# A change to a kernel

A Trainium2 kernel in raw Bass. Each change is traced through the code before it is run; then its result is given, and at the end why.

## The inputs

From the reference program:

~~~python
D_MODEL = 1024
BATCH = 1
SEQ = 1024
DEPTH = 1
DEC_BATCH = 1
DEC_SEQ = 64
PAST_LEN = 128
CHUNK = 64
HEAD_DIM = 64
MIX_WIDTH = D_MODEL
W_A = MIX_WIDTH // 2
W_B = MIX_WIDTH - W_A
H_A = W_A // HEAD_DIM
H_B = W_B // HEAD_DIM
N_PREV_CHUNKS = 8
BAND_CHUNKS = N_PREV_CHUNKS + 1
BAND_PAST = N_PREV_CHUNKS * CHUNK
REL_CLIP = 128
N_REL = 2 * REL_CLIP + 1
Q_BLOCK = 128
N_GROUPS = 4
EXPERTS_PER_GROUP = 8
N_EXPERTS = N_GROUPS * EXPERTS_PER_GROUP
TOP_K_IN_GROUP = 2
D_EXPERT = D_MODEL // 4
IN_COLS = 3 * W_A + H_A + 3 * W_B
SPLITS = (W_A, 2 * W_A, 3 * W_A, 3 * W_A + H_A, 3 * W_A + H_A + W_B, 3 * W_A + H_A + 2 * W_B)
N_MOD = 6
RMS_EPS = 1e-6
ATTN_SCALE = HEAD_DIM ** -0.5
FORGET_BIAS_INIT = 3.0
kernel_name = 'hymba_fox_chunkband_hmoe_stream_step'
~~~

The reference program's inputs, by name, type and shape:

~~~text
x_prompt: float32 [1, 1024, 1024]
x_sample: float32 [1, 64, 1024]
cache_k_a: float32 [1, 1, 128, 8, 64]
cache_v_a: float32 [1, 1, 128, 8, 64]
cache_logf_a: float32 [1, 1, 128, 8]
cache_k_b: float32 [1, 1, 128, 8, 64]
cache_v_b: float32 [1, 1, 128, 8, 64]
c_prompt: float32 [1, 1024]
c_sample: float32 [1, 1024]
w_ada: float32 [1, 1024, 6144]
b_ada: float32 [1, 6144]
norm_mix: float32 [1, 1024]
norm_ffn: float32 [1, 1024]
w_in: float32 [1, 1024, 3080]
b_fgate: float32 [1, 8]
rel_bias: float32 [1, 8, 257]
onorm_a: float32 [1, 512]
onorm_b: float32 [1, 512]
w_out: float32 [1, 1024, 1024]
w_router_group: float32 [1, 1024, 4]
b_router_group: float32 [1, 4]
w_router_expert: float32 [1, 1024, 32]
b_router_expert: float32 [1, 32]
w_gate: float32 [1, 32, 1024, 256]
w_up: float32 [1, 32, 1024, 256]
w_down: float32 [1, 32, 256, 1024]
norm_final: float32 [1024]
~~~

## The kernel

This version passes the check below. Parts that the changes do not touch are left out, as marked.

~~~python
from contextlib import ExitStack
import concourse.bass as bass
from concourse import mybir
F32 = mybir.dt.float32
F32R = mybir.dt.float32r
I32 = mybir.dt.int32
ALU = mybir.AluOpType
ACT = mybir.ActivationFunctionType
AX = mybir.AxisListType
P = 128
D = 1024
NC = D // P
SEQ, DEC, PAST = 1024, 64, 128
NT = SEQ // P
# ... lines 15 to 44 left out
K_ID, K_ONES = 0, P
# ... lines 46 to 81 left out
class Scope:
# ... lines 83 to 85 left out
    def sb(self, name, shape, dt=F32):
        return self.ctx.enter_context(self.nc.sbuf_tensor(f"{self.name}_{name}_sb", shape, dt))
    def ps(self, name, shape, dt=F32):
        return self.ctx.enter_context(self.nc.psum_tensor(f"{self.name}_{name}_ps", shape, dt))
    def sem(self, name):
        self.sems.append(self.ctx.enter_context(self.nc.semaphore(f"{self.name}_{name}_sem")))
# ... lines 92 to 95 left out
    def __call__(self, ins, wait=True):
# ... lines 97 to 100 left out
def build(nc, a, o):
    with ExitStack() as ctx:
# ... lines 103 to 106 left out
        rows_all = keep.sb("rows_all", [P, NT + 1, D])
# ... lines 108 to 110 left out
        k = dict(
            waited=waited,
            consts=consts, vecs=vecs, mod=mod, rows_all=rows_all,
# ... lines 114 to 178 left out
def modulate_in(nc, s, a, o, k, hT, w_split):
# ... lines 180 to 184 left out
    w_ada = [k["rows_all"][:, 4 * j:4 * j + 4, :].rearrange("p t (a n) -> p (t a) n", a=2) for j in range(2)]
    w_ada += [s.sb("w_ada", [P, NC, D // 2])[:, :, :]]
    far = k["rows_all"][:, NT, :].bitcast(I32)
# ... lines 188 to 223 left out
    def _(sp):
# ... lines 225 to 262 left out
    def _(pool):
# ... lines 264 to 279 left out
    def _(act):
# ... lines 281 to 347 left out
    def _(pe):
        ident = consts[:, K_ID:K_ID + P]
# ... lines 350 to 360 left out
        def transpose_x(t):
# ... lines 362 to 366 left out
            for c in range(NC):
                ins = pe.transpose(xT_ps[j][:, c, 0:r], x[0:r, t, c * P:(c + 1) * P], ident[0:r, 0:r])
# ... lines 369 to 418 left out
    def _(dve):
# ... lines 420 to 501 left out
def attention(nc, s, a, o, k, hT, w_parts):
    consts, rows_all, vecs, mod = k["consts"], k["rows_all"], k["vecs"], k["mod"]
    ident = consts[:, K_ID:K_ID + P]
# ... lines 505 to 521 left out
    wo_raw, wo_hi = (rows_all[:, 0:NT, pair_columns(n)] for n in (ALL - 1, ALL - 2))
    gate_rows = rows_all[0:GATE_ROWS, NT, pair_columns(ALL - 1)]
# ... lines 524 to 530 left out
    def late_w(n):
        j = W_HOME[n]
        return rows_all[:, 4 * j:4 * j + 4, :].rearrange("p t (a n) -> p (t a) n", a=2)
# ... lines 534 to 606 left out
    def _(sp):
# ... lines 608 to 639 left out
        def store(n, name, rows, stored):
            sp.wait_ge(pT_out, turn["rows", n, PIECES.index((K if name == "k" else V, 2))] + 1)
            t0 = NT - o["k_b_prompt"].shape[0] // P if banded(n) else 0
            dst = o[f"{name}_{group(n)}_prompt"][:, columns(n)]
            sp.dma_start(dst.rearrange("(t p) n -> p t n", p=P), rows[:, t0:NT, :]).then_inc(stored, 16)
            sp.dma_start(o[f"{name}_{group(n)}_sample"][:, columns(n)], rows[0:DEC, NT, :]).then_inc(stored, 16)
# ... lines 646 to 712 left out
    def _(pool):
# ... lines 714 to 731 left out
        def normalise(n, t0, t1):
# ... lines 733 to 736 left out
            for lo, hi in ((t0, min(t1, NT)), (max(t0, NT), t1)):
                if lo < hi:
                    r = rows_of(lo)
                    heads = rows_all[0:r, lo:hi, pair_columns(n)].rearrange("p t (h n) -> p t h n", n=HD)
# ... lines 741 to 770 left out
    def _(pe):
# ... lines 772 to 789 left out
        def to_rows(n, p):
# ... lines 791 to 795 left out
            for m in range(3):
                r = rows_of(3 * c + m)
                ins = pe.transpose(pT_ps[e % 2][0:r, m, :], exact[:, m * P:m * P + r], ident)
            ins.then_inc(pT_ready, 1)
        def cache_columns(n):
# ... lines 801 to 803 left out
            pe.transpose(pT_ps[e % 2][:, 0, :], cache_k[:, :], ident).then_inc(pT_ready, 1)
        def gate_columns():
# ... lines 806 to 808 left out
            pe.transpose(pT_ps[e % 2][0:GATE_ROWS, 0, :], mod[:, G1:G2 + 1, :, :].rearrange("p s c n -> p (s c n)"), ident)\
              .then_inc(pT_ready, 1)
        def scores(n, at):
            t, r, kb, wide, _ = tile(n, at)
# ... lines 813 to 838 left out
        def transpose(n, at, h):
            t, r, kb, _, u = tile(n, at)
            pe.wait_ge(exp_done, 2 * u + h + 1)
            for quad, (b0, b1) in enumerate(quads(n, at)):
                e = turn["probs", n, at, h, quad]
                pe.wait_ge(pT_out, e - 1)
                for b in range(b0, b1):
                    m = kb[b][1]
                    ins = pe.transpose(pT_ps[e % 2][0:m, b - b0, 0:r], probs[h][0:r, b * P:b * P + m], ident[0:r, 0:r])
                ins.then_inc(pT_ready, 1)
        def values(n, at):
            t, r, kb, _, u = tile(n, at)
# ... lines 851 to 856 left out
            for b, (_, m, vt) in enumerate(kb):
# ... lines 858 to 862 left out
        def back(n, at):
            t, r, _, _, u = tile(n, at)
            pe.wait_ge(oT_out, u + 1)
            pe.transpose(o_ps[0:r, P:2 * P], oT[:, 0:r], ident).then_inc(back_ready, 1)
        def logf_columns():
# ... lines 868 to 870 left out
            for t in range(TILES):
                r = rows_of(t)
                ins = pe.transpose(pT_ps[e % 2][0:r, 0, 8 * t:8 * t + 8], (z[:, t * P:t * P + P] if t < NT else z_end), ident[0:8, 0:8])
# ... lines 874 to 921 left out
    def _(dve):
# ... lines 923 to 980 left out
        def move_pT(n, at, h):
            t, r, kb, _, u = tile(n, at)
# ... lines 983 to 1036 left out
        for n in range(ALL):
            for at in range(TILES):
# ... lines 1039 to 1052 left out
                t, r, _, _, u = tile(n, at)
# ... lines 1054 to 1057 left out
    def _(act):
# ... lines 1059 to 1089 left out
        def columns_out(n, at):
            t, r, _, _, u = tile(n, at)
            act.wait_ge(o_ready, u + 1)
            act.activation(oT[:, 0:r], o_ps[:, 0:r], ACT.Copy).then_inc(oT_out, 1)
        def rows_out(n, at):
            t, r, _, _, u = tile(n, at)
# ... lines 1096 to 1101 left out
            for h in range(2):
                ins = act.activation(rows_all[0:r, t, first + HD * h:first + HD * h + HD],
# ... lines 1104 to 1106 left out
        def head_squares(n, at):
            t, r, _, _, u = tile(n, at)
# ... lines 1109 to 1116 left out
            for h in range(2):
                ins = act.activation(squares[0:r, h, :], rows_all[0:r, t, first + HD * h:first + HD * h + HD], ACT.Square,
# ... lines 1119 to 1163 left out
def mix_out(nc, s, a, o, k):
    consts, rows_all, route = k["consts"], k["rows_all"], k["route"]
    waited = k["waited"]
    ident = consts[:, K_ID:K_ID + P]
# ... lines 1168 to 1172 left out
    earlier = s.sb("earlier", [P, P])
# ... lines 1174 to 1186 left out
    before = s.sb("before", [P, NE])
# ... lines 1188 to 1221 left out
    def _(sp):
# ... lines 1223 to 1246 left out
    def _(pool):
# ... lines 1248 to 1259 left out
        for t in range(TILES):
            r = rows_of(t)
            if not late(t):
                pool.wait_ge(x_ld, 16 * (t + 1))
                pool.wait_ge(y_used, t + 1)
                pool.tensor_tensor(rows_all[0:r, t, :], y[0:r, :], x[0:r, :], ALU.add).then_inc(x1_done, 1)
# ... lines 1266 to 1276 left out
    def _(pe):
        def transpose_o(t):
# ... lines 1279 to 1281 left out
            for c in range(NC):
                ins = pe.transpose(oT_ps[:, c, 0:r], rows_all[0:r, t, c * P:(c + 1) * P], ident[0:r, 0:r])
# ... lines 1284 to 1297 left out
        def transpose_h(t):
# ... lines 1299 to 1302 left out
            for c in range(NC):
                ins = pe.transpose(h2T_ps[:, c, 0:r], h2[0:r, c * P:(c + 1) * P], ident[0:r, 0:r])
            ins.then_inc(h2T_ready, 1)
        def route(t):
            r, (_, g) = rows_of(t), group(t)
# ... lines 1308 to 1352 left out
        for m in range(2):
            lane = slice(BLOCK * m, BLOCK * m + BLOCK)
            pe.matmul(h2T_ps[lane, 0, 0:LOOK], cols[:, m:m + 1].to_broadcast([P, BLOCK]), ident[:, 0:LOOK],
                      start=True, stop=True)
        for m in range(2):
            pe.matmul(y_ps[0:1, m * LOOK:(m + 1) * LOOK], cols[:, 2 + m:3 + m], ident[:, 0:LOOK], start=True, stop=True)
        pe.matmul(y_ps[0:1, T_ROUNDS:T_ROUNDS + 1], cols[:, 4:5], ident[:, 0:1], start=True, stop=True)\
          .then_inc(table_ready, 1)
    @block.scalar
    def _(act):
# ... lines 1363 to 1384 left out
        def square(t):
# ... lines 1386 to 1389 left out
            act.activation(y[0:r, :], rows_all[0:r, t, :], ACT.Square, accum_out=ms[0:r, :]).then_inc(xsq_done, 1)
# ... lines 1391 to 1402 left out
    def _(dve):
# ... lines 1404 to 1408 left out
        def gated(t):
# ... lines 1410 to 1415 left out
            if late(t):
                dve.wait_ge(x_ld, 16 * (t + 1))
                dve.wait_ge(y_used, t + 1)
                dve.tensor_tensor(rows_all[0:r, t, :], y[0:r, :], x[0:r, :], ALU.add).then_inc(x1_done, 1)
# ... lines 1420 to 1423 left out
        def scale_h2(t):
# ... lines 1425 to 1429 left out
            dve.scalar_tensor_tensor(h2[0:r, :], rows_all[0:r, t, :], rstd[0:r, 0:1], a2[0:r, cond_of(t), :],
# ... lines 1431 to 1549 left out
def experts(nc, s, a, o, k):
# ... lines 1551 to 1553 left out
    ident = consts[:, K_ID:K_ID + P]
# ... lines 1555 to 1564 left out
    gu_all_ps = s.ps("gu", [P, 2, 512])
    gu_ps = [gu_all_ps[:, j, :] for j in range(2)]
# ... lines 1567 to 1569 left out
    rows_all = k["rows_all"]
# ... lines 1571 to 1573 left out
    sum_ps = [xT_ps[:, :, :].rearrange("p c n -> p (c n)"), gu_all_ps[:, :, :].rearrange("p c n -> p (c n)"), y_ps[:, :]]
# ... lines 1575 to 1619 left out
    def _(sp):
# ... lines 1621 to 1666 left out
    @block.gpsimd
    def _(pool):
        def listing(p):
            pool.indirect_dma_start(entry[:, p, :], None, k["lists"], bass.IndirectOffsetOnAxis(ap=at[:, p:p + 1], axis=0),
                                    bounds_check=LISTS - 1, oob_is_err=False).then_inc(listed[p % 4], 16)
        def gather(p):
            pool.wait_ge(listed[p % 4], 16 * (p // 4 + 1))
            pool.indirect_dma_start(x[p % 3][:, :], None, k["h2"], bass.IndirectOffsetOnAxis(ap=entry[:, p, 0:1], axis=0),
                                    bounds_check=TOK - 1, oob_is_err=False).then_inc(gathered[p % 3], 16)
        for p in range(3):
            listing(p)
        for j in range(3):
            pool.memset(x[j][:, :], 0.0).then_inc(x_zeroed, 1)
        pool.wait_ge(x_zeroed, 3)
        for p in range(3):
            gather(p)
        for p in range(3, 6):
            listing(p)
        pool.memset(half[:, :], -0.5).then_inc(half_set, 1)
        n = look(pool, T_ROUNDS, 0, 1, ROUNDS)
        def gather_ahead(p):
            pool.wait_ge(xT_ready, p - 2)
            gather(p)
        gather_ahead(3)
        listing(6)
        gather_ahead(4)
        def body(p, n):
            following(pool, p + 5, n, lambda: gather_ahead(p + 5))
            pool.wait_ge(y_out_act, p + 1)
            pool.wait_ge(y_out_dve, p + 1)
            pool.indirect_dma_start(k["yrows"], bass.IndirectOffsetOnAxis(ap=entry[:, p, 1:2], axis=0), y[p % 2][:, :], None,
                                    bounds_check=2 * TOK - 1, oob_is_err=False).then_inc(scattered[p % 2], 16)
            following(pool, p + 7, n, lambda: listing(p + 7))
        in_rounds(pool, n, body)
        pool.wait_ge(half_set, 1)
        for t in range(TILES):
            r = rows_of(t)
            pool.wait_ge(sq_done, t + 1)
            pool.tensor_scalar(ms[0:r, t:t + 1], ms[0:r, t:t + 1], 1.0 / D, EPS, ALU.mult, ALU.add).then_inc(ms_done, 1)
            pool.wait_ge(ms_done, t + 1)
            pool.tensor_tensor(rstd[0:r, t:t + 1], ms[0:r, t:t + 1], half[0:r, :], ALU.pow).then_inc(rstd_done, 1)
    @block.tensor
    def _(pe):
        def transpose_x(p):
            pe.wait_ge(gathered[p % 3], 16 * (p // 3 + 1))
            for c in range(NC):
                ins = pe.transpose(xT_ps[:, c, :], x[p % 3][:, c * P:(c + 1) * P], ident)
            ins.then_inc(xT_ready, 1)
        def gate_up(p):
            slot = look(pe, T_SLOT, p, 0, SLOTS - 1)
            need = look(pe, T_NEED, p, 1, NE)
            alone(pe, loaded, need, waited)
            pe.wait_ge(gu_ld[p % 3], 16 * (p // 3 + 1))
            pe.wait_ge(xT_out_act, p + 1)
            pe.wait_ge(xT_out_dve, p + 1)
            for c in range(NC):
                pe.matmul(gu_ps[p % 2][LANE[0], :], xT[:, c, LANE[0]],
                          a_gu[:, bass.ds(slot, 1), c, :].rearrange("p a n -> p (a n)"),
                          start=(c == 0), stop=(c == NC - 1))
                ins = pe.matmul(gu_ps[p % 2][LANE[1], :], xT[:, c, LANE[1]], b_gu[p % 3][:, c, :],
                                start=(c == 0), stop=(c == NC - 1))
            ins.then_inc(gu_ready, 1)
        def transpose_hidden(p):
            pe.wait_ge(hidden_done, p + 1)
            for c in range(2):
                ins = pe.transpose(hT_ps[:, c * P:(c + 1) * P], gate[:, c * P:(c + 1) * P], ident)
            ins.then_inc(hT_ready, 1)
        def down(p):
            slot = look(pe, T_SLOT, p, 0, SLOTS - 1)
            pe.wait_ge(dn_ld[p % 2], 16 * (p // 2 + 1))
            pe.wait_ge(hT_out, p + 1)
            if p:
                pe.wait_ge(y_out_act, p)
                pe.wait_ge(y_out_dve, p)
            for n in range(2):
                half = slice(512 * n, 512 * n + 512)
                for c in range(2):
                    pe.matmul(y_ps[LANE[0], half], hT[:, c, LANE[0]],
                              a_dn[:, bass.ds(slot, 1), c, half].rearrange("p a n -> p (a n)"),
                              start=(c == 0), stop=(c == 1))
# ... lines 1747 to 1757 stand in the diff
        transpose_x(1)
        def body(p, n):
            if p % 2 == 0:
                gate_up(p + 1)
                transpose_hidden(p)
                following(pe, p + 2, n, lambda: transpose_x(p + 2))
            elif p + 1 < STEPS:
                if p // 2 + 1 < SURE:
                    gate_up(p + 1)
                    transpose_hidden(p)
                    transpose_x(p + 2)
                else:
                    with pe.If(n > p // 2 + 1):
                        gate_up(p + 1)
                        transpose_hidden(p)
                        transpose_x(p + 2)
                    with pe.Else():
                        transpose_hidden(p)
            else:
# ... lines 1777 to 1782 stand in the diff
            if t >= 3:
                pe.wait_ge(gated, t - 2)
            for n in range(0, D, 512):
                pe.matmul(sum_ps[t % 3][0:r, n:n + 512], ident[0:r, 0:r], ya[0:r, t, n:n + 512], start=True, stop=False)
                ins = pe.matmul(sum_ps[t % 3][0:r, n:n + 512], ident[0:r, 0:r], yb[0:r, t, n:n + 512], start=False, stop=True)
            ins.then_inc(summed, 1)
    @block.scalar
    def _(act):
        def expert(p):
            return look(act, T_EXPERT, p, 0, NE - 1)
        def load_gu(p, ex):
            weights(act, ex, b_gu[p % 3][:, :, :], None, gu_ld[p % 3], None)
        def load_dn(p, ex):
            weights(act, ex, None, b_dn[p % 2][:, :, :], None, dn_ld[p % 2])
        def move_xT(p):
            act.wait_ge(xT_ready, p + 1)
            act.activation(xT[:, 0:4, :], xT_ps[:, 0:4, :], ACT.Copy).then_inc(xT_out_act, 1)
        def silu(p):
            act.wait_ge(gu_ready, p + 1)
            if p:
                act.wait_ge(hT_ready, p)
            act.activation(gate[:, :], gu_ps[p % 2][:, 0:DE], ACT.Silu).then_inc(gate_done, 1)
        held = {p: expert(p) for p in (1, 2)}
        load_gu(1, held[1])
        load_dn(1, held[1])
        move_xT(0)
        n = look(act, T_ROUNDS, 0, 1, ROUNDS)
        following(act, 2, n, lambda: load_gu(2, held[2]))
        silu(0)
        move_xT(1)
        def body(p, n):
            following(act, p + 3, n, lambda: load_gu(p + 3, expert(p + 3)))
            following(act, p + 2, n, lambda: move_xT(p + 2))
            if p % 2 == 0:
                silu(p + 1)
            else:
                following(act, p + 1, n, lambda: silu(p + 1))
            act.wait_ge(y_ready, p + 1)
            if p >= 2:
                act.wait_ge(scattered[p % 2], 16 * (p // 2))
            act.activation(y[p % 2][:, 0:512], y_ps[:, 0:512], ACT.Copy, scale=entry[:, p, 2:3].bitcast(F32))\
               .then_inc(y_out_act, 1)
            following(act, p + 2, n, lambda: load_dn(p + 2, expert(p + 2)))
        in_rounds(act, n, body)
        for t in range(TILES):
            r = rows_of(t)
            act.wait_ge(sq_done, t)
            act.wait_ge(x_done, t + 1)
            act.activation(squares[0:r, :], ya[0:r, t, :], ACT.Square, accum_out=ms[0:r, t:t + 1]).then_inc(sq_done, 1)
    @block.vector
    def _(dve):
        own = Own(dve, own_dve)
        blocks = nb[:, :, :].rearrange("p a n -> p (a n)")
        one = consts[:, K_ONES:K_ONES + 2 * NE]
        own(dve.tensor_scalar(some[:, :], blocks, 0.0, None, ALU.is_gt))
        own(dve.tensor_tensor(first[:, :], ended[:, :], blocks, ALU.subtract), wait=False)
        own(dve.tensor_tensor_scan(rank[:, :], one, some[:, :], 0.0, ALU.mult, ALU.add))
        own(dve.scalar_tensor_tensor(first[:, :], first[:, :], steps[:, 0:1], some[:, :], ALU.is_lt, ALU.mult))
        own(dve.tensor_reduce(cols[:, 4:5], first[:, :], AX.X, ALU.add), wait=False)
        own(dve.tensor_tensor(held[:, :], done[:, 0, :], some[:, :], ALU.mult))
        own(dve.tensor_reduce(count[:, :], held[:, :], AX.X, ALU.add))
        own(dve.scalar_tensor_tensor(cols[:, 1:2], count[:, :], 1.0, cols[:, 4:5], ALU.add, ALU.min))
        own(dve.tensor_scalar(count[:, :], cols[:, 1:2], -1.0, None, ALU.add))
        own(dve.tensor_scalar(ahead_i[:, :], count[:, :], 86.0, None, ALU.mult))
        own(dve.tensor_scalar(ahead_i[:, :], ahead_i[:, :], 8, None, ALU.logical_shift_right))
        own(dve.tensor_copy(over[:, :], ahead_i[:, :]))
        own(dve.scalar_tensor_tensor(cols[:, 0:1], over[:, :], -float(SLOTS), count[:, :], ALU.mult, ALU.add))
        own(dve.tensor_scalar(held[:, :], rank[:, :], index, None, ALU.is_le))
        own(dve.tensor_reduce(count[:, :], held[:, :], AX.X, ALU.add))
        own(dve.tensor_scalar(over[:, :], count[:, :], float(NE), -float(NE), ALU.is_ge, ALU.mult))
        own(dve.tensor_tensor(count[:, :], count[:, :], over[:, :], ALU.add))
        own(dve.tensor_scalar(cols[:, 2:3], count[:, :], float(NE - 1), None, ALU.min))
        own(dve.tensor_scalar(held[:, :], rank[:, :], -1.0, index, ALU.add, ALU.is_le))
        own(dve.tensor_tensor(held[:, :], held[:, :], blocks, ALU.mult))
        own(dve.tensor_reduce(count[:, :], held[:, :], AX.X, ALU.add))
        dve.tensor_tensor(cols[:, 3:4], count[:, :], steps[:, :], ALU.min).then_inc(cols_done, 1)
        dve.wait_ge(table_ready, 1)
        dve.tensor_copy(table[:, T_SLOT:T_ROUNDS], y_ps[0:1, 0:4 * LOOK + 1]).then_inc(table_set, 1)
        def move_xT(p):
            dve.wait_ge(xT_ready, p + 1)
# ... lines 1863 to 1883 left out
        def residual(t):
# ... lines 1885 to 1889 left out
            dve.tensor_tensor(out, out, rows_all[0:r, t, :], ALU.add).then_inc(x_done, 1)
# ... lines 1891 to 1981 left out
~~~

## The check

Each version is built for the chip and then run in the instruction-level simulator with its race detector on. The run must end, and the outputs must be finite and agree with the reference within bounds. A version can fail by a data race, a semaphore race, a deadlock, NaN or inf, wrong values, a read of memory that it has not written, or a refusal by the build. The simulator fills memory that was never written with NaN and refuses most reads of bytes that still belong to an earlier tile.

## Change 1, to the kernel above

~~~diff
--- before.py
+++ after.py
@@ -1747,11 +1747,16 @@
                     ins = pe.matmul(y_ps[LANE[1], half], hT[:, c, LANE[1]], b_dn[p % 2][:, c, half],
                                     start=(c == 0), stop=(c == 1))
             ins.then_inc(y_ready, 1)
+        def run_up(m):
+            for _ in range(m):
+                pe.matmul(gu_all_ps[:, 0, :], ident, rows_all[:, 0, 0:512], start=True, stop=True)
+        run_up(3)
         pe.wait_ge(cols_done, 1)
         for m in range(4):
             pe.matmul(y_ps[0:1, m * LOOK:(m + 1) * LOOK], cols[:, m:m + 1], ident[:, 0:LOOK], start=True, stop=True)
         pe.matmul(y_ps[0:1, 4 * LOOK:4 * LOOK + 1], cols[:, 4:5], ident[:, 0:1], start=True, stop=True)\
           .then_inc(table_ready, 1)
+        run_up(2)
         transpose_x(0)
         pe.wait_ge(table_set, 1)
         gate_up(0)
@@ -1777,6 +1782,7 @@
                 transpose_hidden(p)
             down(p)
         in_rounds(pe, look(pe, T_ROUNDS, 0, 1, ROUNDS), body)
+        run_up(12)
         for t in range(TILES):
             r = rows_of(t)
             pe.wait_ge(back[t], 32)
~~~

### Trace

1. The diff, hunk by hunk.
 - Hunk 1 defines `run_up(m)`: m matmuls into `gu_all_ps[:, 0, :]`, stationary `ident`, moving `rows_all[:, 0, 0:512]`, `start=True, stop=True`, no increment. `run_up(3)` comes before `pe.wait_ge(cols_done, 1)`.
 - Still in hunk 1, `run_up(2)` sits between the table matmuls and `transpose_x(0)`.
 - Hunk 2 puts `run_up(12)` after `in_rounds(...)` and before the `sum_ps` loop.
 - No semaphore, buffer or allocation changes.

2. Are the operands legal? `gu_all_ps` is `s.ps("gu", [P, 2, 512])`, F32 by default, so index 0 gives 512 × 4 = 2048 bytes. The Trainium skill's PSUM page limits one matmul output to one 2 KiB bank, which this fills if the tensor starts on a bank; `gu_ps[0]` already takes full-width matmuls as one output. `ident` is [128, 128] and the moving operand [128, 512], both in SBUF, giving [128, 512]. `rows_all` is F32 by the default of `keep.sb`; `ident` already pairs with it in `pe.transpose(oT_ps[:, c, 0:r], rows_all[...], ident[0:r, 0:r])`, and as stationary operand with `ya` in the sum loop. Legal.

3. Who wrote `rows_all[:, 0, 0:512]` before `run_up(3)`? In `mix_out`, tile 0 with r = 128 gets `tensor_tensor(rows_all[0:r, t, :], y, x, ALU.add).then_inc(x1_done, 1)`, on GpSimd or Vector according to `late(t)`. All 128 partitions and 1024 columns are written. Is that ordered with TensorE? `scale_h2(0)` reads the sum to form `h2`, which TensorE transposes in `transpose_h(0)` earlier in its own stream; those waits are left out, but the transposed data depend on them. In `experts`, GpSimd's first actions include `pool.memset(x[j][:, :], 0.0)` with no wait on the previous scope, and Scalar starts `load_gu(1, held[1])` likewise, so the block boundary already has to separate the scopes. The same boundary covers reuse of the PSUM bank.

4. Does anything in `experts` write `rows_all` meanwhile? The printed use is `dve.tensor_tensor(out, out, rows_all[0:r, t, :], ALU.add)`, a read. Its `out` is defined in left-out lines; the next reader after `x_done` is Square on `ya[0:r, t, :]`, which points to `ya`. Two readers of this SBUF tensor do not conflict.

5. Can the opening runs collide in bank 0 of `gu`? Its first reader is `silu(0)`, behind `act.wait_ge(gu_ready, 1)`. That increment rides on the last matmul of `gate_up(0)`, issued after `run_up(3)` and `run_up(2)`. The skill states that MATMULs start and complete in program order, so all five writes have landed. The Vector reader is in left-out lines, but its result needs `gate_up(0)` too.

6. Do leftover bits spoil `gate_up(0)`? `run_up` sets has_written over the bank. `gate_up(0)` opens each lane with `start=(c == 0)`, which overwrites and clears the bits of the quadrants it writes. The new matmuls finish before that group opens, and none falls between its c = 0 and c = 7. The table matmuls use `y_ps`, a separate tensor.

7. `run_up(12)`: can a reader still be in bank 0? Take the last round, p = 2n − 2 and 2n − 1. At p = 2n − 2, `gate_up(2n − 1)` writes bank 1, then `transpose_hidden(2n − 2)` waits `hidden_done` ≥ 2n − 1. At p = 2n − 1 no further gate_up runs (for the conditional form, `n > p // 2 + 1` is n > n, false), and `transpose_hidden(2n − 1)` waits `hidden_done` ≥ 2n. Bank 0's last contents, step 2n − 2, were consumed before count 2n − 1. Is the Scalar read covered? `silu(2n − 2)` writes `gate` and raises `gate_done`; the hidden product needs that gate. The Vector wait is left out, but `gate_up(2n)` in a longer run reuses bank 0 behind exactly this `hidden_done` condition. Scalar's `following(act, p + 1, n, ...)` guards a stray `silu(2n)`.

8. Does `run_up(12)` harm the tail? `sum_ps[0]` is `xT_ps`; `sum_ps[1]` is `gu_all_ps`, first used at t = 1. Its first matmul for each 512 columns has `start=True`, so the stale result is overwritten, in TensorE order. No reader touches bank 0 until `summed` reaches 2. At t = 4 and 7 no `run_up` follows.

9. Waits: `run_up` contains none and increments nothing, so `gu_ready`, `table_ready` and `summed` keep their counts; no cycle or new semaphore race arises. The values written are finite and never read.

10. No fault follows. The riskiest access is `run_up(12)` into bank 0, closed by `pe.wait_ge(hidden_done, p + 1)` in the last `transpose_hidden`. The forecast is a pass, with small doubt over left-out Vector lines.

Verdict before the run: it passes the check (chance of passing: 92 in 100).

### Result

The version passed the check. It also gave the right result on a Trainium2 chip.

## Why change 1 passed

A near version failed with a data race:

~~~text
PsumBankConflict: PSUM bank conflict (core 0): Activation READ(moe_gu_ps) and the earlier PE WRITE(moe_gu_ps) both use PSUM bank 2, partitions 0-31, and nothing orders them: the earlier instruction is PE instruction #4826 and engine Activation is only synchronized with PE instructions through #4816.
Prior Instruction I-12769 :  PE Matmult out=[dt.float32@moe_gu_ps_set:[[1024, 128], [1, 512]]] in=[dt.float32@keep_rows_all_sb_set:[[9216, 128], [1, 512]], dt.float32@keep_consts_sb_set:[[403, 128], [1, 128]]] start_tensor_calc=True stop_tensor_calc=True tile_size=(128, 128) tile_position=(0, 0) 
[cut]
~~~

From that version to this one:

~~~diff
--- before.py
+++ after.py
@@ -1757,4 +1757,5 @@
         pe.matmul(y_ps[0:1, 4 * LOOK:4 * LOOK + 1], cols[:, 4:5], ident[:, 0:1], start=True, stop=True)\
           .then_inc(table_ready, 1)
+        run_up(2)
         transpose_x(0)
         pe.wait_ge(table_set, 1)
@@ -1781,5 +1782,4 @@
                 transpose_hidden(p)
             down(p)
-        run_up(2)
         in_rounds(pe, look(pe, T_ROUNDS, 0, 1, ROUNDS), body)
         run_up(12)
~~~

The extra matmuls overwrite `gu_all_ps[:, 0, :]`, which is `gu_ps[0]`, so each must come after the bank's earlier reads are done and before the matmul group that its next reader waits on.

The run that could most easily have broken is `run_up(2)`. Here it precedes `transpose_x(0)` and `gate_up(0)`. `silu(0)` waits `gu_ready` ≥ 1, raised by the last matmul of `gate_up(0)`. The Trainium skill's TensorE page states that MATMULs start and complete in program order, so the wait covers `run_up(3)` and `run_up(2)` too. The `start=(c == 0)` matmuls then replace the stale data.

The near version issued `run_up(2)` just before `in_rounds`, after `gate_up(0)` and `transpose_x(1)`. Its message says Activation is synchronized with PE only through #4816, while the write is #4826. The reader is likely `silu(0)`: its wait passes on `gate_up(0)` and says nothing of later matmuls. The write could also replace the gate values before they are read; that outcome was not run.

After the rounds, `run_up(12)` follows the last `transpose_hidden`, whose `pe.wait_ge(hidden_done, p + 1)` comes after the gate is used. The Vector reader's lines are left out, so that half rests on the pass. Rule: a wait on a matmul's increment covers that matmul and the matmuls before it, not a later write to the same bank (code and message).

The trace in hindsight. The forecast was right. Step 5 decided it: `gu_ready` comes from a matmul issued after both opening runs, and PE order covers them. The near version shows `run_up(2)` failing once it is issued after that increment. Step 3 rested on left-out lines for the boundary between scopes and for the waits in `mix_out`; steps 5 and 7 did so for the Vector reader, and step 4 for `out`. The simulator pass shows no fault at those places, and the chip run gave the right result. Step 2's condition on where the tensor starts is not contradicted: the message names PSUM bank 2 for this write, and this version was built and passed.

To carry over. When filler matmuls write a PSUM bank that another engine also reads, check that they are issued before the matmul group whose increment releases its next reader, and after a wait or block boundary that proves the bank's earlier reads are done.
